# A change to a kernel

A Trainium2 kernel in Tile. Each change is traced through the code before it is run; then its result is given, and at the end why.

## The inputs

From the reference program:

~~~python
D_MODEL = 1024
BATCH = 1
SEQ = 512
DEPTH = 2
N_A = DEPTH // 2
N_B = DEPTH - N_A
N_VRES = max(N_A - 1, 0)
HEAD_DIM = 64
N_HEADS = D_MODEL // HEAD_DIM
D_FF = 4 * D_MODEL
DECAY_LORA = 64
AAA_LORA = 64
MV_LORA = 32
GATE_LORA = 160
Q_BLOCK = 128
N_MOD = 6
NORM_EPS = 1e-6
GN_EPS = 64e-5
L2_EPS = 1e-12
DEPTH_2 = 1
DN_HEADS = 8
DN_HEAD_DIM = 128
DN_WIDTH = DN_HEADS * DN_HEAD_DIM
CONV_K = 5
CHUNK = 64
MLA_HEADS = 8
Q_LORA = 512
KV_LORA = 256
NOPE_DIM = 128
ROPE_DIM = 64
V_DIM = 128
QK_DIM = NOPE_DIM + ROPE_DIM
MLA_WIDTH = MLA_HEADS * V_DIM
ROPE_THETA = 10000.0
N_EXPERTS = 16
CAPACITY_FACTOR = 2
D_EXPERT = 1024
N_BRANCHES = 2
EPS = 1e-6
IN_SPLITS = (3 * DN_WIDTH,
             DN_WIDTH,
             2 * DN_HEADS,
             2 * DN_HEADS,
             Q_LORA,
             KV_LORA,
             ROPE_DIM,
             N_BRANCHES * D_MODEL)
N_IN = sum(IN_SPLITS)
_drawn_inputs = setup_inputs
def setup_inputs(seed=0):
    out = dict(first_inputs(seed))
    for name, value in second_inputs(seed + 1).items():
        if name != "x":
            out[name + "_2"] = value
    return out
def setup_inputs(seed=0):
    import zlib
    import numpy as np
    out = dict(_drawn_inputs(seed))
    spreads = {}
    factors = {'rw_w1': 8.0,
     'rw_w2': 8.0,
     'rw_kk': 5.01,
     'rw_ka': 4.448,
     'rw_lnw': 4.926,
     'rw_lnb': 8.0,
     'kv_norm_g': 8.0,
     'kv_mod_b': 8.0,
     'kv_kg': 8.0,
     'fx_qg': 8.0,
     'final_g': 2.766,
     'b_mod_2': 3.941,
     'g_mix_2': 5.59,
     'a_log_2': 2.767,
     'dn_o_gain_2': 7.481,
     'q_gain_2': 8.0,
     'w_uq_2': 4.487,
     'kv_gain_2': 8.0,
     'g_ffn_2': 4.936}
    for name, (base, spread) in spreads.items():
        noise = np.random.default_rng([zlib.crc32(name.encode()), seed]).standard_normal(out[name].shape)
        drawn = base * np.exp(spread * noise) if base else spread * noise
        out[name] = __import__('jax').numpy.asarray(drawn.astype(out[name].dtype))
    for name, factor in factors.items():
        out[name] = (out[name] * factor).astype(out[name].dtype)
    return out
~~~

## The kernel

This version passes the check below. Parts that the changes do not touch are left out, as marked.

~~~python
import contextlib
import itertools
import numpy as _np
import concourse.bass as bass
import concourse.bacc as _bacc
import concourse.tile as _tile
from concourse import mybir
from concourse.bass_utils import run_bass_kernel_spmd as _run
F32 = mybir.dt.float32
F32R = mybir.dt.float32r
I32 = mybir.dt.int32
AF = mybir.ActivationFunctionType
OP = mybir.AluOpType
AX = mybir.AxisListType
PSUM = bass.MemoryType.PSUM
DRAM = bass.MemoryType.DRAM
D = 1024
T = 512
KT = 8
NF = 23
NS = 24
NG = 12
PL = 2
FI = (1, 1, 0)
# ... lines 25 to 34 stand in the diff
def _consts():
    c = {}
    i = _np.arange(128)
    c["ident"] = _np.eye(128)
    c["ones"] = _np.ones((128, 128))
    s, t = (i % 64)[:, None], _np.arange(64)[None, :]
    c["gmask"] = _np.concatenate([s < t, s <= t], 1)
    s1 = _np.tile((_np.arange(512) % 64 != 0)[None], (128, 1))
    for nh in (1, 2):
        hs, sl = _np.zeros((128, 2, 32)), _np.zeros((128, 8, nh))
        for hd in range(nh):
            for a in range(2):
                for b in (0, 16):
                    hs[hd * 64:hd * 64 + 128 // nh, a, nh * a + hd + b] = 1
                    for j in range(4):
                        sl[32 * j + nh * a + hd + b, 4 * a + j, hd] = 1
        c[f"hsum{nh}"], c[f"hsel{nh}"] = hs.reshape(128, 64), sl.reshape(128, 8 * nh)
    c["part"] = _np.stack([i % 32 >= 16, _np.where(i % 32 < 16, 1, -1)], 1)
    s2 = _np.concatenate([_np.zeros((128, 384)), _np.where(i[None, :] <= i[:, None], 0.0, -1e30)], 1)
    c["bo2"] = i[:, None] // 64 == _np.arange(2)[None]
    c["modsel"] = (i[:, None] % 32 == i[None, :] % 32) * 1.0
    c["le"] = i[:, None] <= i[None, :]
    c["lt"] = i[:, None] < i[None, :]
    c["ge"] = i[:, None] >= i[None, :]
    c["gt"] = i[:, None] > i[None, :]
    c["qscale"] = _np.where(i[:, None] % 16 == 0, 128.0 ** -0.5, 1.0)
    c["invf"] = (10000.0 ** (-(i % 32) / 32.0))[:, None]
    rot = _np.zeros((128, 128))
    for m in range(128):
        rot[m + 32 if m % 64 < 32 else m - 32, m] = -1.0 if m % 64 < 32 else 1.0
    c["rot"] = rot
    c["iota64"] = _np.tile(_np.arange(1, 65)[None], (128, 1))
    vals = [1e-6, 64e-5, 4e-6, 1e-12]
    c["eps"] = _np.tile(_np.array(vals)[None], (128, 1))
    out, off, o = [], {}, 0
    for k in _LASTING + [k for k in c if k not in _LASTING]:
        v = c[k].astype(_np.float32)
        out.append(v)
        off[k] = (o, v.shape[1])
        o += v.shape[1]
    masks = _np.stack([s1, s2]).astype(_np.float32)
    return _np.ascontiguousarray(_np.concatenate(out, 1)), off, masks
_LASTING = ["ident", "ones", "modsel", "iota64", "eps"]
_COLS = [
    ("c", 8), ("c_2", 8), ("mod_b", 96), ("norm_mix_g", 16), ("norm_mlp_g", 16),
# ... lines 80 to 99 left out
class K:
    def __init__(self, tc, nc, A, coff, poff):
        self.tc, self.nc, self.A = tc, nc, A
# ... lines 103 to 106 left out
        self.loads = []
# ... lines 108 to 111 left out
    def s(self, dt=F32, shape=None):
        if self.fs:
            return self.fp.tile([128, 512], dt, name=self.nm("f"), tag="f")
        return self.sp.tile([128, 512] if shape is None else shape, dt, name=self.nm("s"), tag="s")
    def psr(self):
        return self.bank("b")
    def ps(self):
        return self.bank("f" if self.fb else "b")
# ... lines 120 to 136 left out
    def wsplit(self, src, shape, lo_eng=None):
# ... lines 138 to 141 left out
        for sl, ap in src:
            self.loads.append(nc.sync.dma_start(raw[:, :, sl], ap).ins)
# ... lines 144 to 163 left out
    def dense_fm(self, W, h, n0, n1, use, kt0=0):
        self.dense_cols(W, h, [[(c, min(128, n1 - c))] for c in range(n0, n1, 128)], use, kt0)
    def dense_cols(self, W, h, tiles, use, kt0=0, pre=(), first=0):
# ... lines 167 to 170 left out
        for n, (m0, m1) in enumerate(zip(m0s, m0s[1:])):
            grp = tiles[m0:m1]
            runs, ms, o = [], [], 0
            for t in grp:
                ms.append((o, sum(w for _, w in t)))
# ... lines 176 to 181 left out
            late = m0 and self.hold
# ... lines 183 to 193 left out
            pts = [self.ps() for _ in ms]
# ... lines 195 to 200 left out
            for i, pt in enumerate(pts):
                use(m0 + i, pt)
    def dense_tm(self, W, h, n0, n1, use):
        self.dense_tmc(W, h, [[(c, 512)] for c in range(n0, n1, 512)], use)
    def dense_tmc(self, W, h, blocks, use):
# ... lines 206 to 208 left out
        for cb, runs in enumerate(blocks):
            pts = [self.ps() for _ in range(4)]
            ks = self.wel // 512
            for k0 in range(0, nk, ks):
                src, o = [], 0
                kn = min(ks, nk - k0)
                for c, cw in runs:
                    src.append((slice(o, o + cw), W[k0 * 128:(k0 + kn) * 128, c:c + cw].rearrange("(k p) n -> p k n", p=128)))
                    o += cw
                hi, lo = self.wsplit(src, [128, kn, w])
                for k in range(kn):
                    for tt in range(4):
                        a, b = h[k0 + k]
                        at, bt = a[:, tt * 128:tt * 128 + 128], b[:, tt * 128:tt * 128 + 128]
                        nc.tensor.matmul(pts[tt][:, :w], at, hi[:, k], start=(k0 + k == 0), stop=False)
                        nc.tensor.matmul(pts[tt][:, :w], at, lo[:, k], start=False, stop=False)
                        nc.tensor.matmul(pts[tt][:, :w], bt, hi[:, k], start=False, stop=(k0 + k == nk - 1))
            for tt in range(4):
                use(cb, tt, pts[tt])
    def headsum(self, pss, sqs, a, nh):
        for j, sq in enumerate(sqs):
            self.nc.tensor.matmul(pss[32 * j:32 * j + 32], self.cst(f"hsum{nh}")[:, a * 32:a * 32 + 32], sq,
                                  start=(a == 0), stop=(a == 1), skip_group_check=True)
# ... lines 232 to 250 left out
    def mod_setup(self):
        nc = self.nc
        self.crep = {}
        for n in ("c", "c_2"):
            ca = self.mp.tile([128, 8], F32, name=self.nm("ca"))
            nc.scalar.activation(ca, self.col(n, 0, 8), AF.Silu)
# ... lines 257 to 259 left out
    def mod_gen(self, jobs):
        nc = self.nc
        steps = [(job, hb, kh, j) for job in jobs for hb in range(2) for kh in range(2) for j in (0, 2)]
        def load(i):
            (_, W, v, _, _), hb, kh, j = steps[i]
            raw = self.mq.tile([128, 2, 512], F32, name=self.nm("mr"), tag="mr", bufs=4)
            r0, c0 = kh * 512 + j * 128, v * 1024 + hb * 512
            nc.sync.dma_start(raw, W[r0:r0 + 256, c0:c0 + 512].rearrange("(k p) n -> p k n", p=128))
            return raw
        held = [load(i) for i in range(3)]
        for i, ((cn, W, v, bias, out), hb, kh, j) in enumerate(steps):
            if i + 3 < len(steps):
                held.append(load(i + 3))
# ... lines 273 to 277 left out
            for d in range(2):
                q = slice(32 * (j + d), 32 * (j + d) + 32)
                nc.tensor.matmul(pt[q], self.crep[cn][:, kh * 4 + j + d, :], raw[:, d],
                                 start=(kh == 0), stop=(kh == 1), skip_group_check=True)
# ... lines 282 to 290 left out
    def mod_vgen(self, jobs):
        nc = self.nc
        steps = [(job, hb, k) for job in jobs for hb in range(2) for k in range(0, 8, 2)]
        def load(i):
            (_, W, v, _, _), hb, k = steps[i]
            raw = self.mq.tile([128, 2, 512], F32, name=self.nm("mr"), tag="mr", bufs=4)
            c0 = v * 1024 + hb * 512
            nc.sync.dma_start(raw, W[k * 128:k * 128 + 256, c0:c0 + 512].rearrange("(k p) n -> p k n", p=128))
            return raw
        held = [load(i) for i in range(3)]
        for i, ((cn, W, v, bias, out), hb, k) in enumerate(steps):
            if i + 3 < len(steps):
                held.append(load(i + 3))
# ... lines 304 to 306 left out
            for d in range(2):
                c = self.crep[cn][:, k + d, 0:1]
# ... lines 309 to 312 left out
            if hb and k == 6:
                pt = self.bank("m")
                a3 = acc.rearrange("p h (m i) -> p (h m) i", i=128)
                for j in range(4):
                    q = slice(32 * j, 32 * j + 32)
                    nc.tensor.matmul(pt[q, 0:256], self.cst("ones")[:, 0:32], a3[:, :, q], start=True, stop=True,
                                     skip_group_check=True)
# ... lines 320 to 330 left out
    def sumsq(self, xT, w=None):
        nc = self.nc
        accs, terms = [], []
        for k, x in enumerate(xT):
            sq = self.s()
            if k == len(xT) - PL and w is None:
                self.norm_table()
            if w is None:
# ... lines 339 to 374 left out
    def norm_mod(self, xT, rstd, G, sh, new=None):
        nc = self.nc
        out, ts, hs = [], [], []
        for k in range(len(xT) + 2):
            if k < len(xT):
                t = self.s()
                nc.vector.scalar_tensor_tensor(t, xT[k], G[:, k:k + 1], rstd, op0=OP.mult, op1=OP.mult)
# ... lines 382 to 402 left out
    def mod_pgen(self, job):
        nc = self.nc
        cn, W, v, bias, out = job
        held = []
        for i in range(8):
            r0, c0 = i % 4 * 256, v * 1024 + i // 4 * 512
            raw = self.s(), self.s()
            for d in range(2):
                nc.sync.dma_start(raw[d], W[r0 + d * 128:r0 + d * 128 + 128, c0:c0 + 512])
# ... lines 412 to 414 left out
        for i in range(8):
            raw, pt = held.pop(0), pts[i // 4]
            for d in range(2):
                g = 2 * (i % 2) + d
                nc.tensor.matmul(pt[32 * g:32 * g + 32], self.crep[cn][:, 2 * (i % 4) + d, :], raw[d], start=(i % 4 < 2),
                                 stop=(i % 4 > 1), skip_group_check=True)
            yield
        po = self.ps()
        for i, pt in enumerate(pts):
            tp = self.s()
            nc.vector.transpose(tp, pt)
            nc.tensor.matmul(po[:, i * 16:i * 16 + 16], self.cst("modsel"), tp[:, 0:512:32], start=(i == 0), stop=(i == 1),
                             skip_group_check=True)
# ... lines 428 to 431 left out
    def rwkv(self, x_dram, G, sh, gt, xT):
        nc, tc, A = self.nc, self.tc, self.A
# ... lines 434 to 437 left out
        for k in range(KT):
            t = self.s()
            nc.vector.scalar_tensor_tensor(t, xT[k], G[:, k:k + 1], rstd, op0=OP.mult, op1=OP.mult)
# ... lines 441 to 457 left out
        for k in range(KT):
            xw, xa = mix(1, k), mix(4, k)
            nc.tensor.matmul(pwa[0:64], wa[:, k, 0:64], xw, start=(k == 0), stop=(k == 7), skip_group_check=True)
            nc.tensor.matmul(pwa[64:128], wa[:, k, 64:128], xa, start=(k == 0), stop=(k == 7), skip_group_check=True)
# ... lines 462 to 501 left out
        V = [[None, None] for _ in range(4)]
# ... lines 503 to 536 left out
        AR = [[None, None] for _ in range(8)]
        BK = [[None, None] for _ in range(8)]
        pbon = self.ps()
        held = []
# ... lines 541 to 545 left out
        def sum_bonus(p, prod):
            for tt in range(4):
                nc.tensor.matmul(pbon[:, tt * 16 + 2 * p:tt * 16 + 2 * p + 2], prod[:, tt * 128:tt * 128 + 128],
                                 self.cst("bo2"), start=(p == 0 and tt == 0), stop=(p == 7 and tt == 3),
                                 skip_group_check=True)
        def make_r(p, pt):
# ... lines 552 to 556 left out
            W = self.wp.tile([128, 8, 65], F32, name=self.nm("W"), tag="w65")
# ... lines 558 to 595 left out
        with tc.tile_pool(name="rwb", bufs=2, side="right", reuse_waits="tile") as bp:
# ... lines 597 to 604 left out
            def prepare(hf):
# ... lines 606 to 609 left out
                for p in range(8):
# ... lines 611 to 614 left out
                    for ci in range(4):
                        cs = slice(ci * 128, ci * 128 + 128)
                        for hd in range(2):
                            q = slice(hd * 64, hd * 64 + 64)
                            nc.tensor.matmul(pts[hd][:, cs], bk[q, cs], ar[q, cs], start=(ci == 0), stop=(ci == 3),
                                             skip_group_check=True)
# ... lines 621 to 682 left out
                for ub in range(0, 32, 16):
                    pt = self.ps()
                    for u in range(16):
                        for q0, q1 in qs:
                            nc.tensor.matmul(pt[q1, u * 32:u * 32 + 32], GBh[q0, ub + u, 32:64], TT[q0, ub + u],
                                             start=(u == 0), stop=(u == 15), skip_group_check=True)
# ... lines 689 to 691 left out
                    for u in range(16):
                        for q0, q1 in qs:
                            nc.tensor.matmul(pt[q0, u * 32:u * 32 + 32], W1[q1, ub + u], GBh[q1, ub + u, 32:64],
                                             start=(u == 0), stop=(u == 15), skip_group_check=True)
# ... lines 696 to 714 left out
            GH = []
# ... lines 716 to 751 left out
            step = lambda n, m: [next(z, None) for z in [gt8] * n + [bn8] * m]
            pr1 = prepare(1)
            with self.behind(100000, slots=False):
                next(pr1)
# ... lines 756 to 761 left out
            for c in range(8):
                hf, ci = c // 4, c % 4
                if c == 4:
                    with tc.issue_after(self.last_pe()), self.behind(0, slots=False):
# ... lines 766 to 775 left out
                for g in range(2):
                    zy[g] = self.ps()
                    for hh in range(8):
                        for o, cx in ((0, ca), (64, cr)):
                            nc.tensor.matmul(zy[g][o:o + 64, hs[hh]], X[hf][8 * g + hh][:, cx], sv[g][:, hs[hh]],
                                             start=(hh == 0), stop=(hh == 7 and o == 0), skip_group_check=True)
# ... lines 782 to 791 left out
                for hh in range(8):
                    for g in range(2):
                        nc.tensor.matmul(pu[g][0:64, hs[hh]], GB[hf][gq[g], hh * 4 + ci, 0:64], z[g][gq[g], hs[hh]],
                                         start=(hh == 0), stop=(hh == 7), skip_group_check=True)
# ... lines 796 to 799 left out
                if c < 7:
                    pn = self.ps()
                    for hh in range(8):
                        o = ci * 128 + (hh % 2) * 64
                        for g in range(2):
                            nc.tensor.matmul(pn[gq[g], hs[hh]], BKt[hf][(8 * g + hh) // 2][:, o:o + 64], sv[g][:, hs[hh]],
                                             start=(hh == 0), stop=(hh == 7), skip_group_check=True)
# ... lines 807 to 809 left out
                for hh in range(8):
                    for g in range(2):
                        nc.tensor.matmul(zy[g][64:128, hs[hh]], GB[hf][gq[g], hh * 4 + ci, 64:128], us[g][gq[g], hs[hh]],
                                         start=False, stop=(hh == 7), skip_group_check=True)
# ... lines 814 to 820 left out
                if c > 3:
                    with tc.issue_after(mid), self.behind(150, slots=False):
# ... lines 823 to 837 left out
        for p in range(8):
# ... lines 839 to 842 left out
            G, H = GH[p]
            nc.vector.scalar_tensor_tensor(G, pa, self.col("rw_lnw", p), G, op0=OP.mult, op1=OP.mult)
            nc.vector.tensor_tensor(G, G, H, op=OP.add)
            z.append(self.split(G, lo_eng=nc.gpsimd if p % 4 else nc.vector))
# ... lines 847 to 854 left out
        next(self.rest)
        self.dense_cols(A["rw_wo"], z, [[(c, 128)] for c in range(0, D, 128)], use_o, pre=pre, first=1)
        return xo
    def mlp(self, xT, G, sh, gt, up, down, sp, fill, pre=(), prime=None):
# ... lines 859 to 862 left out
        h = self.norm_mod(xT, rstd, G, sh)
# ... lines 864 to 887 left out
        held = [score(u) for u in units[:ahead]]
# ... lines 889 to 893 left out
    def fox(self, xT, Gkv, shkv, G, sh, gt):
        nc, tc, A = self.nc, self.tc, self.A
# ... lines 896 to 906 left out
        if FI[1]:
            with self.behind(50, slots=False):
                next(self.rest)
# ... lines 910 to 944 left out
        on = self.s()
# ... lines 946 to 955 left out
        V = [[None, None] for _ in range(4)]
# ... lines 957 to 960 left out
        h = self.norm_mod(xT, rstd, G, sh)
# ... lines 962 to 978 left out
        def gate(p):
            with self.behind(50, slots=False):
# ... lines 981 to 1028 left out
        def finish(u, L):
# ... lines 1030 to 1045 left out
            for sb in range(qt + 1):
                nc.tensor.matmul(po[p][q, qt * 128:N], V[sb][hh // 8][:, vs], t[:, sb * 128:sb * 128 + 128],
                                 start=(sb == 0 and qt == 0), stop=(sb == qt), skip_group_check=True)
# ... lines 1049 to 1058 left out
        if FI[2]:
            next(self.rest)
# ... lines 1061 to 1083 left out
    def behind(self, by=1000000, slots=True):
# ... lines 1085 to 1087 left out
        self.fs, self.fb = slots, True
# ... lines 1089 to 1091 left out
    def run(self, gen):
        for _ in gen:
            pass
    def dense_gen(self, chunks, ps, los):
# ... lines 1096 to 1109 left out
        for i, (W, kt0, nk, tiles, h, use, tm) in enumerate(chunks):
            hi, lo = nxt
            h = h() if callable(h) else h
            if tm:
                wd = sum(w for _, w in tiles[0])
                outs = [(hi, lo, [(a[:, tt * 128:tt * 128 + 128], b[:, tt * 128:tt * 128 + 128]) for a, b in h], tt, 128, wd) for tt in range(4)]
            else:
                outs, o = [], 0
                for j, t in enumerate(tiles):
                    w = sum(w for _, w in t)
# ... lines 1120 to 1133 left out
    def fm_chunks(self, W, cols, h, use, nk=8, kt0=0, per=1):
# ... lines 1135 to 1138 left out
    def dn_gates(self, pt):
        nc, A = self.nc, self.A
# ... lines 1141 to 1143 left out
        T = lambda n: self.mp.tile([128, 4, 16], F32, name=n, bufs=1)
        B, Gm, w, e, l, sm = (T(n) for n in ("gB", "gG", "gw", "ge", "gl", "gs"))
# ... lines 1146 to 1152 left out
        nc.scalar.activation(B, v[:, :, 0:16], AF.Tanh, scale=0.5)
        nc.vector.tensor_tensor(Gm, v[:, :, 16:32], rep[:, 1:2].to_broadcast([128, 4, 16]), op=OP.add)
        nc.vector.tensor_scalar(B, B, 0.5, 0.5, op0=OP.mult, op1=OP.add)
# ... lines 1156 to 1169 left out
        for a, b in (("le", "ge"), ("gt", "lt"), ("ones", "ones")):
            pt = self.ps()
            for d, mk in enumerate((a, b)):
                nc.tensor.matmul(pt[:, 0:64].rearrange("p (t h) -> p t h", h=16)[:, :, d * 8:d * 8 + 8], self.cst(mk),
                                 Gm[:, :, d * 8:d * 8 + 8], start=(d == 0), stop=True, skip_group_check=True)
# ... lines 1175 to 1180 left out
        nc.vector.tensor_scalar(nB, B, -1.0, None, op0=OP.mult)
        nc.vector.tensor_tensor(BL, B, EL, op=OP.mult)
        return dict(B=B, G=Gm, EG=EG, ET=ET, nEG=nEG, nB=nB, BL=BL)
    def tri_inverse2(self, bp, UB):
# ... lines 1185 to 1216 left out
        for u in range(16):
            for x, y, o in xy:
                nc.tensor.matmul(pt[Q[y], u * 32:u * 32 + 32], UB[Q[x], o + u, Q[y]], T1[Q[x], o + u],
                                 start=(u == 0), stop=(u == 15), skip_group_check=True)
# ... lines 1221 to 1223 left out
        for u in range(16):
            for x, y, o in xy:
                nc.tensor.matmul(pt[Q[x], u * 32:u * 32 + 32], W1[Q[y], u], UB[Q[y], o + u, Q[y]],
                                 start=(u == 0), stop=(u == 15), skip_group_check=True)
# ... lines 1228 to 1234 left out
        H = [slice(0, 64), slice(64, 128)]
# ... lines 1236 to 1240 left out
        for ub in (0, 8):
            pt = self.ps()
            for u in range(8):
                for x, y, o in xy:
                    nc.tensor.matmul(pt[x, u * 64:u * 64 + 64], UB[x, o + ub + u, x], idn[x, x],
                                     start=(u == 0), stop=(u == 7), skip_group_check=True)
            nc.scalar.activation(T2[:, ub:ub + 8], pair(pt), AF.Copy)
        yield 0.7
        for ub in (0, 8):
            pt = self.ps()
            for u in range(8):
                for x, y, o in xy:
                    nc.tensor.matmul(pt[y, u * 64:u * 64 + 64], UB[x, o + ub + u, y], T2[x, ub + u],
                                     start=(u == 0), stop=(u == 7), skip_group_check=True)
            nc.vector.tensor_copy(W2[:, ub:ub + 8], pair(pt))
        yield 0.7
        for ub in (0, 8):
            pt = self.ps()
            for u in range(8):
                for x, y, o in xy:
                    nc.tensor.matmul(pt[x, u * 64:u * 64 + 64], W2[y, ub + u], UB[y, o + ub + u, y],
                                     start=(u == 0), stop=(u == 7), skip_group_check=True)
# ... lines 1263 to 1282 left out
    def dn_group(self, bp, tiles, gi, gs, Zs, out):
# ... lines 1284 to 1320 left out
        for i in range(4):
# ... lines 1322 to 1327 left out
            for d in range(2):
# ... lines 1329 to 1331 left out
                for c, cs in enumerate(csl):
                    nc.scalar.activation(bm[:, cs], self.cst(incl), AF.Copy, scale=gs["G"][:, c, dh:dh + 1])
                pe = self.ps()
                for cs in csl:
                    nc.tensor.matmul(pe[:, cs], self.cst(A), bm[:, cs], start=(cs.start == 0), stop=True, skip_group_check=True)
# ... lines 1337 to 1342 left out
            for cs in csl:
                nc.tensor.matmul(pk[:, cs], kT[i][:, cs], kT[i][:, cs], start=(cs.start == 0), stop=True, skip_group_check=True)
                nc.tensor.matmul(pq[:, cs], kT[i][:, cs], qT[i][:, cs], start=(cs.start == 0), stop=True, skip_group_check=True)
# ... lines 1346 to 1361 left out
        for st in range(4):
            cc = (st, 3 - st)
            Z, pz = [None, None], [None, None]
            if st > 0:
                pk, pq = [self.ps(), self.ps()], [None, None]
                for d in range(2):
                    for i in range(4):
                        nc.tensor.matmul(pk[d][:, hsl[i]], kT[i][:, csl[cc[d]]], S[d][:, hsl[i]], start=(i == 0), stop=True, skip_group_check=True)
# ... lines 1370 to 1372 left out
                for d in range(2):
                    c = cc[d]
                    pq = self.ps()
                    for i in range(4):
                        nc.tensor.matmul(pq[:, hsl[i]], qT[i][:, csl[c]], S[d][:, hsl[i]], start=(i == 0), stop=True, skip_group_check=True)
                    if O[c] is None:
# ... lines 1379 to 1386 left out
            for d in range(2):
                c = cc[d]
                pz = self.ps()
                for i in range(4):
                    nc.tensor.matmul(pz[:, hsl[i]], UB[:, d * 16 + i * 4 + c, :], V[i][:, csl[c]] if st == 0 else Z[d][:, hsl[i]],
                                     start=(i == 0), stop=True, skip_group_check=True)
# ... lines 1393 to 1396 left out
                for i in range(4):
                    nc.scalar.activation(VN[d][:, hsl[i]], pz[:, hsl[i]], AF.Copy, scale=col(gs["B"], c, d, i))
            yield 1.5
            if st < 3:
                for d in range(2):
                    c = cc[d]
                    pn = self.ps()
                    for i in range(4):
                        nc.tensor.matmul(pn[:, hsl[i]], KTk[i][:, csl[c]], VS[d][:, hsl[i]], start=(i == 0), stop=True, skip_group_check=True)
# ... lines 1406 to 1412 left out
            for d in range(2):
                c = cc[d]
                po = self.ps()
                for i in range(4):
                    nc.tensor.matmul(po[:, hsl[i]], IN[d][i][:, csl[c]], VN[d][:, hsl[i]], start=(i == 0), stop=True, skip_group_check=True)
                if O[c] is None:
# ... lines 1419 to 1446 left out
    def mixer(self, H, bpm):
        nc, tc, A = self.nc, self.tc, self.A
# ... lines 1449 to 1453 left out
        W = A["w_in_2"]
# ... lines 1455 to 1498 left out
        with self.behind(2000000, slots=False):
# ... lines 1500 to 1503 left out
            for _ in range(62):
                next(gen)
# ... lines 1506 to 1517 left out
        self.open_slots(SL)
# ... lines 1519 to 1544 left out
    def rope(self, x, cs, sn, rows=128):
        nc = self.nc
        q = slice(0, rows)
        pr = self.ps()
        nc.tensor.matmul(pr[q], self.cst("rot")[q, q], x[q], start=True, stop=True)
        t = self.s()
        nc.vector.tensor_tensor(t[q], pr[q], sn[q], op=OP.mult)
        nc.gpsimd.tensor_tensor(x[q], x[q], cs[q], op=OP.mult)
        nc.gpsimd.tensor_tensor(x[q], x[q], t[q], op=OP.add)
    def mla_gen(self, cks, H, out):
        nc, A = self.nc, self.A
# ... lines 1556 to 1583 left out
        Qd, Kt, V = [None] * 12, [], [[None] * 4 for _ in range(2)]
# ... lines 1585 to 1614 left out
        W, wu, wk = A["w_in_2"], A["w_uq_2"], A["w_ukv_2"]
# ... lines 1616 to 1627 left out
        def load(h):
            if h < 8:
                if h % 2 == 0:
                    QR[h // 2] = self.fetch(Qd[8 + h // 2])
                r = QR[h // 2]
                a = self.s(F32R)
                q = [slice(0, 64), slice(64, 128)][::1 - 2 * (h % 2)]
                nc.scalar.activation(a[q[0]], r[q[0]], AF.Copy)
                nc.gpsimd.tensor_tensor(a[q[1]], r[q[0]], a[q[0]].bitcast(F32), op=OP.subtract)
                QK[h] = self.split(self.fetch(Qd[h]), lo_eng=nc.gpsimd) + (a, q[0]) + self.split(Kt[h], lo_eng=nc.vector)
                Kt[h] = None
        def score(u):
            h, qt = u
            if h == 0 and qt == 0:
                load(0)
            if qt == 0:
                load(h + 1)
# ... lines 1645 to 1664 left out
        def finish(u, L):
# ... lines 1666 to 1679 left out
            for sb in range(4):
                nc.tensor.matmul(po[0][:, dq], V[h // 4][sb][:, o:o + 128], t[:, sb * 128:sb * 128 + 128],
                                 start=(sb == 0 and qt == 0), stop=(sb == 3), skip_group_check=True)
# ... lines 1683 to 1690 left out
        held = [score(u) for u in units[:3]]
# ... lines 1692 to 1698 left out
    def route(self, xT, G, sh, meanwhile):
        nc, A = self.nc, self.A
# ... lines 1701 to 1707 left out
        with self.behind(0, slots=False):
# ... lines 1709 to 1712 left out
            nc.vector.tensor_tensor(wg[:, :, 0:16], wr, bc(G), op=OP.mult)
# ... lines 1714 to 1719 left out
        for k in range(KT):
# ... lines 1721 to 1725 left out
            nc.tensor.matmul(p4[j:j + 32], wg[:, k], xT[k], start=(k < 4), stop=False, skip_group_check=True)
            nc.tensor.matmul(p4[j:j + 32], w1, sq, start=False, stop=(k > 3), skip_group_check=True)
# ... lines 1728 to 1730 left out
        for tt in range(4):
            nc.tensor.matmul(pl[:, tt * 32:tt * 32 + 32], l4[:, tt * 128:tt * 128 + 128], self.cst("modsel")[:, 0:32],
                             start=(tt == 0), stop=(tt == 3), skip_group_check=True)
# ... lines 1734 to 1763 left out
        for t, a in zip((sel, cnt), pos):
# ... lines 1765 to 1767 left out
            v = pp[:, 0:64].rearrange("p (t e) -> p t e", e=16)
            if t is sel:
                nc.scalar.activation(a, v, AF.Copy)
            else:
                nc.vector.tensor_tensor(a, v, pos[0], op=OP.mult)
        return aff, pos[1]
    def experts(self, ring, xT, gain, sh, gt):
        nc, tc, A = self.nc, self.tc, self.A
        idn = self.cst("ident")
        ht = []
        def token_major(rs):
            for tt in range(4):
                row = []
                for b in range(2):
                    pt = self.ps()
                    for j in range(4):
                        nc.tensor.transpose(pt[:, j * 128:j * 128 + 128], xT[4 * b + j][:, tt * 128:tt * 128 + 128], idn)
                    t, hi, lo = self.s(), self.s(F32R), self.s(F32R)
                    nc.scalar.activation(t, pt, AF.Copy, scale=rs[:, tt:tt + 1])
                    nc.scalar.activation(hi, t, AF.Copy)
                    nc.gpsimd.tensor_tensor(lo, t, hi.bitcast(F32), op=OP.subtract)
                    row.append((hi, lo))
                ht.append(row)
        aff, pos = self.route(xT, gain, sh, token_major)
        iot = self.cst("iota64")
        XE, OH = [[None] * 4 for _ in range(4)], [[None] * 2 for _ in range(4)]
        OT = [None] * 8
        def hots(hp):
            for tt in range(4):
                if tt % 2 == 0:
                    OH[hp][tt // 2] = self.s(F32R)
                o = (tt % 2) * 256
                nc.vector.tensor_tensor(OH[hp][tt // 2][:, o:o + 256].rearrange("p (e s) -> p e s", s=64),
                                        pos[:, tt, 4 * hp:4 * hp + 4].unsqueeze(2).to_broadcast([128, 4, 64]),
                                        iot.unsqueeze(1).to_broadcast([128, 4, 64]), op=OP.is_equal)
        def gather(hp, f):
            pt = self.ps()[:, 0:256]
            fs = slice((f % 4) * 128, (f % 4) * 128 + 128)
            for tt in range(4):
                hi, lo = ht[tt][f // 4]
                oh = OH[hp][tt // 2][:, (tt % 2) * 256:(tt % 2) * 256 + 256]
                nc.tensor.matmul(pt, hi[:, fs], oh, start=(tt == 0), stop=False)
                nc.tensor.matmul(pt, lo[:, fs], oh, start=False, stop=(tt == 3))
            if f % 2 == 0:
                XE[hp][f // 2] = self.s()
# ... lines 1813 to 1824 stand in the diff
            nc.vector.tensor_tensor(h.rearrange("p (t e s) -> p t e s", e=2, s=64),
                                    pos[:, :, 2 * pr:2 * pr + 2].unsqueeze(3).to_broadcast([128, 4, 2, 64]),
                                    iot.unsqueeze(1).unsqueeze(1).to_broadcast([128, 4, 2, 64]), op=OP.is_equal)
            pt, pg = self.ps(), self.ps()
            for tt in range(4):
                nc.tensor.transpose(pt[:, tt * 128:tt * 128 + 128], h4[:, tt], idn)
            for tt in range(4):
                nc.tensor.matmul(pg[:, 0:16], h4[:, tt], aff[:, tt], start=(tt == 0), stop=(tt == 3))
            OT[pr] = self.s(F32R)
            nc.scalar.activation(OT[pr], pt, AF.Copy)
            for e in range(2):
                q = slice(64 * e, 64 * e + 64)
                nc.vector.tensor_copy(gate[q, pr:pr + 1], pg[q, 2 * pr + e:2 * pr + e + 1])
        def rest():
            for fs, hps in ((range(8), (1,)), (range(4), (2, 3)), (range(4, 8), (2, 3))):
                for hp in hps:
                    if fs[0] == 0:
                        hots(hp)
                    for f in fs:
                        gather(hp, f)
                        yield
                    if fs[-1] == 7:
                        OH[hp] = None
            del ht[:]
        pieces = rest()
        hots(0)
        for f in range(GA):
# ... lines 1852 to 1881 stand in the diff
                t = self.s()
                nc.scalar.activation(t, pt, AF.Copy)
                HT.append(t)
            def down(pt, w, k):
                for i in range(len(w[0])):
                    for e in range(2):
                        q = slice(64 * e, 64 * e + 64)
                        o = ((k + i) % 4) * 128 + 64 * e
                        n = w[e][i].shape[-1]
                        last = nc.tensor.matmul(pt[q, :n], HT[(k + i) // 4][:, o:o + 64], w[e][i], start=(k + i == 0), stop=(k + i == 7),
                                                skip_group_check=True)
                return last
            def add(py, ms):
                n = 128 * len(ms)
                hi, lo = self.s(F32R), self.s(F32R)
                nc.scalar.activation(hi[:, :n], py[:, :n], AF.Copy, scale=gate[:, pr:pr + 1])
                nc.vector.scalar_tensor_tensor(lo[:, :n], py[:, :n], gate[:, pr:pr + 1], hi[:, :n].bitcast(F32), op0=OP.mult, op1=OP.subtract)
                for j, m in enumerate(ms):
                    js = slice(j * 128, j * 128 + 128)
                    pt = self.ps()
                    nc.tensor.matmul(pt, hi[:, js], OT[pr], start=True, stop=False)
                    nc.tensor.matmul(pt, lo[:, js], OT[pr], start=False, stop=True)
                    nc.vector.scalar_tensor_tensor(xT[m], pt, gt[:, m:m + 1], xT[m], op0=OP.mult, op1=OP.add)
            def square(m, add_to=None):
                sq = self.s()
                nc.scalar.activation(sq, xT[m], AF.Square)
                if add_to is not None:
                    nc.vector.tensor_tensor(sq, sq, add_to, op=OP.add)
                return sq
            if pr % 2:
                XE[hp] = None
            W = A["w_down_2"]
# ... lines 1914 to 1920 stand in the diff
                    next(pieces, None)
                for n in range(2):
                    add(Yp[n], range(4 * n, 4 * n + 4))
            else:
                self.ln_exp()
                pss = self.ps()
                sq = left = None
                for m0, m1 in zip(CUT, CUT[1:]):
# ... lines 1929 to 1939 stand in the diff
                            for m in left[1]:
                                sq = square(m, sq)
                            left = None
                    left = py, range(m0, m1)
                for m in range(m0 - 1, 8):
                    with tc.issue_after(last.ins):
                        nc.tensor.matmul(pss, self.cst("ones"), sq, start=(m < m0), stop=(m == 7))
                    if m < m0:
                        add(*left)
                    if m < 7:
                        sq = square(m + 1)
        return pss
    def begin(self, st, slots=66):
        tc, nc = self.tc, self.nc
        self.cp = st.enter_context(tc.tile_pool(name="cp", bufs=1))
        self.mpm = tc.tile_pool(name="mp", bufs=1)
        self.mp = self.mpm.__enter__()
        n0, n1 = sum(self.coff[n][1] for n in _LASTING), sum(w for _, w in self.coff.values())
        self.C = self.cp.tile([128, n0], F32, name="C")
        self.C2 = self.mp.tile([128, n1 - n0], F32, name="C2")
        nc.scalar.dma_start(self.C, self.A["C"][:, :n0])
        nc.scalar.dma_start(self.C2, self.A["C"][:, n0:])
        nP = sum(n for _, n in _COLS) + len(_HEADS)
        self.P = self.mp.tile([128, nP], F32, name="P")
        nc.scalar.dma_start(self.P, self.A["P"])
        self.dp = st.enter_context(tc.tile_pool(name="dp", bufs=1, space=DRAM))
        self.open_psum(b=5, f=2, m=1)
        self.open_mq()
        self.open_slots(slots)
    def open_mq(self):
        self.mqm = self.tc.tile_pool(name=self.nm("mq"), bufs=1, side="right", reuse_waits="tile")
        self.mq = self.mqm.__enter__()
    def open_psum(self, **bufs):
        self.pb = bufs
        self.ppm = self.tc.tile_pool(name=self.nm("pp"), bufs=1, space=PSUM, reuse_waits="tile")
        self.pp = self.ppm.__enter__()
    def close_psum(self):
        self.ppm.__exit__(None, None, None)
    def bank(self, tag):
        return self.pp.tile([128, 512], F32, name=self.nm("ps" + tag), tag=tag, bufs=self.pb[tag])
    def open_slots(self, slots):
        self.scm = self.tc.tile_pool(name=self.nm("sp"), bufs=slots, reuse_waits="tile")
        self.sp = self.scm.__enter__()
    def close_slots(self):
        self.scm.__exit__(None, None, None)
# ... lines 1985 to 1992 left out
    def mods(self, cn, W, b, vs, M):
        return [(cn, W, v, self.col(b[0], b[1] + v * 8, 8), M[:, v]) for v in vs]
    def last_pe(self):
        return next(i for i in reversed(self.nc.cur_bb.bb.instructions) if i.engine == mybir.EngineType.PE)
    def spare(self, n):
        traced = self.nc.cur_bb.bb.instructions
        eng = mybir.EngineType.PE if self.done < 32 else mybir.EngineType.DVE
        last = next(i for i in reversed(traced) if i.engine == eng)
        m = min(n, self.ahead)
        self.ahead -= m
        with self.behind(50, slots=False), self.tc.issue_after(last):
            for _ in range(n - m):
                self.done += 1
                next(self.rest, None)
    def fill(self, n):
        self.ahead += n - 1
        with self.tc.issue_after(self.last_pe()):
            for _ in range(n):
                next(self.rest)
# ... lines 2012 to 2014 left out
    def program(self, out):
        tc, nc, A, col = self.tc, self.nc, self.A, self.col
        with contextlib.ExitStack() as st:
# ... lines 2018 to 2022 left out
            m0, m1, m2 = ("mod_b", 0), ("mod_b", 48), ("b_mod_2", 0)
            xT = self.load_x(A["xT"])
            self.run(self.mod_gen(self.mods("c", A["mod_w"][0], m0, (1, 0), M0)))
            G = self.gain(col("norm_mix_g", 0, 8), M0[:, 1])
            early = self.mods("c", A["mod_w"][0], m0, (2, 4, 3, 5), M0)
            late = (self.mods("c", A["kv_mod_w"], ("kv_mod_b", 0), (1, 0), MK)
                    + self.mods("c", A["mod_w"][1], m1, (1, 0, 2, 4, 3, 5), M1))
# ... lines 2030 to 2034 left out
            xT = self.rwkv(A["xT"], G, M0[:, 0], lambda: self.affine(M0[:, 2], 1.0, 1.0), xT)
            self.need(4)
            G = self.gain(col("norm_mlp_g", 0, 8), M0[:, 4])
            def ahead():
                self.pre = [self.wsplit_slots(A["kv_w"])]
                if FI[1]:
                    next(self.rest)
            xT = self.mlp(xT, G, M0[:, 3], self.affine(M0[:, 5], 1.0, 1.0), A["mlp_up"][0], A["mlp_down"][0], SM[0], FI[0], prime=ahead)
            self.need(12)
            Gk = self.gain(col("kv_norm_g", 0, 8), MK[:, 1])
            G = self.gain(col("norm_mix_g", 8, 8), M1[:, 1])
            xT = self.fox(xT, Gk, MK[:, 0], G, M1[:, 0], self.affine(M1[:, 2], 1.0, 1.0))
            G = self.gain(col("norm_mlp_g", 8, 8), M1[:, 4])
            xT = self.mlp(xT, G, M1[:, 3], self.affine(M1[:, 5], 1.0, 1.0), A["mlp_up"][1], A["mlp_down"][1], SM[1], FI[2], self.pre)
# ... lines 2049 to 2057 left out
            G = self.gain(col("g_mix_2", 0, 8), M2[:, 1])
            nc.vector.tensor_tensor(G, G, col("final_g", 0, 8), op=OP.mult)
            r1, r2 = self.rstd_twice(xT, col("final_g", 0, 8))
            new = lambda: self.fp.tile([128, 512], F32R, name=self.nm("f"), tag="f")
            h = self.norm_mod(xT, r2, G, M2[:, 0], new)
# ... lines 2063 to 2067 left out
            H = [h]
            del h
            Gf = self.gain(col("g_ffn_2", 0, 8), M2[:, 4])
            gl = self.cp.tile([128, 8], F32, name="gl")
            nc.vector.tensor_copy(gl, col("g_final_2", 0, 8))
            mh = self.mixer(H, bpm)
            xT = self.load_x(xd)
            gt = self.affine(M2[:, 2], 0.5, 0.0)
            def use_o(m, pt):
                nc.vector.scalar_tensor_tensor(xT[m], pt, gt[:, m:m + 1], xT[m], op0=OP.mult, op1=OP.add)
            self.dense_fm(A["w_out_2"], mh, 0, D, use_o)
            del mh
            self.close_weights()
            fpm.__exit__(None, None, None)
            rms = [tc.tile_pool(name=f"ring{i}", bufs=n, side="right", reuse_waits="tile") for i, n in enumerate((RR - RE, RE)) if n]
            rgs = [m.__enter__() for m in rms]
            pools = itertools.cycle([rgs[-1]] * RE + [rgs[0]] * (RR - RE))
            ring = lambda: next(pools).tile([128, 2, 1024], F32, name=self.nm("rg"), tag="rg")
            rstd = self.rstd_of(self.experts(ring, xT, Gf, M2[:, 3], M2[:, 5]))
            for k in range(KT):
                nc.vector.scalar_tensor_tensor(xT[k], xT[k], gl[:, k:k + 1], rstd, op0=OP.mult, op1=OP.mult)
                nc.sync.dma_start(out[k * 128:k * 128 + 128], xT[k])
            for m in rms[::-1]:
                m.__exit__(None, None, None)
            self.close_slots()
            self.mpm.__exit__(None, None, None)
            self.close_psum()
    def load_x(self, ap):
        out = []
        for k in range(KT):
            x = self.s()
            self.nc.sync.dma_start(x, ap[k * 128:k * 128 + 128])
            out.append(x)
        return out
_DEV = [
    ("mod_w", "mod_w", None), ("kv_mod_w", "kv_mod_w", None), ("mlp_up", "mlp_up", None), ("mlp_down", "mlp_down", None),
    ("kv_w", "kv_w", None), ("pos", "positions_2", None),
    ("a_log_2", "a_log_2", "row"), ("dt_bias_2", "dt_bias_2", "row"),
] + [(n, n, 0) for n in (
    "rw_wr", "rw_wk", "rw_wv", "rw_wo", "rw_w1", "rw_w2", "rw_a1", "rw_a2", "rw_g1", "rw_g2", "fx_wqg", "fx_wo", "w_mod_2",
    "w_in_2", "w_uq_2", "w_ukv_2", "w_o_dn_2", "w_o_mla_2", "w_out_2", "w_router_2", "w_gate_2", "w_up_2", "w_down_2")]
def kernel(**inputs):
    arrays = {}
    C, coff, arrays["masks"] = _consts()
    P, poff = _pcols(inputs)
    arrays["C"], arrays["P"] = C, P
    arrays["xT"] = _np.ascontiguousarray(_np.asarray(inputs["x"])[0].T)
# ... lines 2115 to 2121 stand in the diff
        A[n] = nc.dram_tensor(nm, a.shape, mybir.dt.from_np(a.dtype), kind="ExternalInput").ap()
        feed[nm] = a
    out = nc.dram_tensor("out_0_dram", (D, T), F32, kind="ExternalOutput").ap()
    with _tile.TileContext(nc) as tc:
        K(tc, nc, A, coff, poff).program(out)
    nc.finalize()
    r = _run(nc, [feed], core_ids=[0])
    return _np.ascontiguousarray(r.results[0]["out_0_dram"].T)[None]
~~~

## The check

Each version is built for the chip and then run in the instruction-level simulator with its race detector on. The run must end, and the outputs must be finite and agree with the reference within bounds. A version can fail by a data race, a semaphore race, a deadlock, NaN or inf, wrong values, a read of memory that it has not written, or a refusal by the build. The simulator fills memory that was never written with NaN and refuses most reads of bytes that still belong to an earlier tile. Tile gives a tile its slot at its first write; tiles of one tag take their slots in the order in which the code first writes them, while other ready work may be reordered; a deadlock over slots is found when the kernel is built.

## Change 1, to the kernel above

~~~diff
--- before.py
+++ after.py
@@ -25,10 +25,9 @@
 CUT = (0, 4, 6, 8)
 LE = (0, 3, 4, 5)
 RR = 16
-RE = 5
-RO = 1
-SL = 38
-GA = 2
+RE = 8
+SL = 42
+GA = 4
 GA_ = (0, 0, 0, 0, 2, 2, 1, 0)
 GB_ = (0, 0, 0, 0, 2, 2, 2, 2)
 SM = (1, 1)
@@ -1813,12 +1812,12 @@
             nc.scalar.activation(XE[hp][f // 2][:, (f % 2) * 256:(f % 2) * 256 + 256], pt, AF.Identity,
                                  scale=gain[:, f:f + 1], bias=sh[:, f:f + 1])
         gate = self.mp.tile([128, 8], F32, name="gate", bufs=1)
-        def load(W, e, k0):
-            w = ring()
+        def load(W, e, k0, kn, c0, cn):
+            w = ring().rearrange("p a n -> p (a n)")[:, :kn * cn].rearrange("p (k n) -> p k n", n=cn)
             with tc.issue_after(between.pop(0)) if between else contextlib.nullcontext():
-                nc.sync.dma_start(w, W[e, k0 * 128:k0 * 128 + 256].rearrange("(k p) n -> p k n", p=128))
+                nc.sync.dma_start(w, W[e, k0 * 128:(k0 + kn) * 128, c0:c0 + cn].rearrange("(k p) n -> p k n", p=128))
             return w
-        between = self.loads[-8:][RO:][:RE]
+        between = self.loads[-14:][:RE]
         def slots(pr):
             h = self.s()
             h4 = h.rearrange("p (t c) -> p t c", c=128)
@@ -1852,30 +1851,29 @@
             gather(0, f)
         for pr in range(8):
             hp = pr // 2
-            G = [self.ps() for _ in range(2)]
-            U = [self.ps() for _ in range(2)]
-            for W, B in ((A["w_gate_2"], G), (A["w_up_2"], U)):
-                for k0 in range(0, 8, 2):
-                    w = [load(W, 2 * pr + e, k0) for e in range(2)]
-                    for k in range(2):
-                        for n in range(2):
+            HT = []
+            for n in range(2):
+                G, U = self.ps(), self.ps()
+                for W, B in ((A["w_gate_2"], G), (A["w_up_2"], U)):
+                    for k0 in (0, 4):
+                        w = [load(W, 2 * pr + e, k0, 4, n * 512, 512) for e in range(2)]
+                        for k in range(k0, k0 + 4):
                             for e in range(2):
                                 q = slice(64 * e, 64 * e + 64)
-                                o = k * 256 + (pr % 2) * 128 + 64 * e
-                                nc.tensor.matmul(B[n][q], XE[hp][k0 // 2][:, o:o + 64], w[e][:, k, n * 512:n * 512 + 512],
-                                                 start=(k0 + k == 0), stop=(k0 + k == 7), skip_group_check=True)
-                    if pr == 0 and B is G and k0 + GA < 8:
-                        for f in (k0 + GA, k0 + GA + 1):
-                            gather(0, f)
-                    if B is U and k0 == 6:
-                        slots(pr)
-                    elif pr or B is U:
-                        next(pieces, None)
-            HT = []
-            for n in range(2):
+                                o = (k % 2) * 256 + (pr % 2) * 128 + 64 * e
+                                nc.tensor.matmul(B[q], XE[hp][k // 2][:, o:o + 64], w[e][:, k - k0],
+                                                 start=(k == 0), stop=(k == 7), skip_group_check=True)
+                        if pr == 0 and n == 0 and B is G:
+                            if k0 == 0:
+                                for f in range(GA, 8):
+                                    gather(0, f)
+                        elif n and B is U and k0:
+                            slots(pr)
+                        else:
+                            next(pieces, None)
                 sg = self.s()
-                nc.scalar.activation(sg, G[n], AF.Silu)
-                nc.vector.tensor_tensor(sg, U[n], sg, op=OP.mult)
+                nc.scalar.activation(sg, G, AF.Silu)
+                nc.vector.tensor_tensor(sg, U, sg, op=OP.mult)
                 pt = self.ps()
                 for j in range(4):
                     nc.tensor.transpose(pt[:, j * 128:j * 128 + 128], sg[:, j * 128:j * 128 + 128], idn)
@@ -1914,7 +1912,7 @@
             if pr < 7:
                 Yp = [self.ps() for _ in range(2)]
                 for k0 in range(0, 8, 2):
-                    w = [load(W, 2 * pr + e, k0) for e in range(2)]
+                    w = [load(W, 2 * pr + e, k0, 2, 0, 1024) for e in range(2)]
                     for k in range(2):
                         for n in range(2):
                             down(Yp[n], [[x[:, k, n * 512:n * 512 + 512]] for x in w], k0 + k)
@@ -1929,11 +1927,8 @@
                     py, n = self.ps(), 128 * (m1 - m0)
                     kn = min(8, 2048 // n)
                     for k0 in range(0, 8, kn):
-                        w = []
-                        for e in range(2):
-                            t = ring().rearrange("p a n -> p (a n)")[:, :kn * n].rearrange("p (k n) -> p k n", n=n)
-                            nc.sync.dma_start(t, W[2 * pr + e, k0 * 128:(k0 + kn) * 128, m0 * 128:m1 * 128].rearrange("(k p) n -> p k n", p=128))
-                            w.append([t[:, k] for k in range(kn)])
+                        w = [load(W, 2 * pr + e, k0, kn, m0 * 128, n) for e in range(2)]
+                        w = [[t[:, k] for k in range(kn)] for t in w]
                         last = down(py, w, k0)
                         if left:
                             add(*left)
@@ -2115,7 +2110,7 @@
     for name, src, i in _DEV:
         a = _np.asarray(inputs[src])
         arrays[name] = _np.ascontiguousarray(a.reshape(1, -1) if i == "row" else a if i is None else a[i])
-    nc = _bacc.Bacc("TRN2", target_bir_lowering=False, num_devices=1)
+    nc = _bacc.Bacc("TRN2", target_bir_lowering=False, num_devices=1, dynamic_dma_scratch_size=1024)
     A, feed = {}, {}
     for n, a in arrays.items():
         nm = f"in_{n}_dram"
~~~

### Trace

1. Hunks in order.
 - Constants: `RE` 5→8, `RO` removed, `SL` 38→42, `GA` 2→4. These touch the split of tag "rg" between two ring pools, the "s" slot count, and the number of early gathers.
 - `load` now takes `kn, c0, cn` and reshapes the ring tile. `between` becomes `self.loads[-14:][:RE]`.
 - The gate/up loop now runs `n` outermost, with two PSUM banks per `n`, four k tiles per load, and gathers, `slots` and `pieces` placed differently.
 - Down loads for `pr < 7` use `load(W, 2 * pr + e, k0, 2, 0, 1024)`.
 - The last expert pair's down loads go through `load` instead of an inline DMA.
 - `Bacc` gets `dynamic_dma_scratch_size=1024`.

2. Is space still enough? A ring tile is 2·1024·4 = 8 KiB per partition. The rings hold (RR−RE)+RE = 8+8 = 16 tiles, 128 KiB, as 11+5 did. Slots go from 38·2 = 76 KiB to 42·2 = 84 KiB, a growth of 8 KiB, both in the mixer, where `self.open_slots(SL)` runs, and in the experts. The Trainium skill (SBUF) gives 224 KiB active and 16 KiB reserved as scratch for software descriptors. If the argument counts bytes per partition, cutting it to 1024 returns 15 KiB. Rings plus slots were 204 KiB, so the rest was at most 4 KiB under 208. Now it is 212 plus at most 4, against 223. The margin is about 7 KiB, and the mixer nets minus 7 KiB.

3. Does any DMA need the smaller scratch? That carveout serves DMAs issued from GpSimd. Every printed `dma_start` is on `nc.sync` or `nc.scalar`, and the printed GpSimd work is `tensor_tensor`. The left-out lines could hold a GpSimd DMA; that cannot be settled here.

4. `load` shapes. Gate/up: `[:, :4*512]` is 2048 elements, the whole tile, viewed as [128,4,512]. The source `W[e, k0*128:(k0+4)*128, c0:c0+512]` is rearranged to [128,4,512], with k0 in {0,4} and c0 in {0,512}; the last row is 1024. Down: kn=2, cn=1024, [128,2,1024]. Last pair: cuts 4, 2, 2 give n=512, kn=4 and n=256, kn=8, both 2048. Index `2 * pr + e` reaches 15 of 16 experts. The last-pair `w` becomes `[[t[:, k] for k in range(kn)] for t in w]`, which is what `down` indexes as `w[e][i]`. Each tile is wholly written over what is read. Closed.

5. `between`: could the new `issue_after` edges form a cycle? `self.loads` receives only `nc.sync.dma_start(...).ins`, appended earlier in the trace, and the expert loads are on the same engine. An edge from an earlier traced load to a later one is forward only. The ring tile's wait for former owners of its bytes is another backward-looking dependency. The first eight `load` calls take ring1's eight tiles (`[rgs[-1]] * RE`), matching eight entries. `load` reads `between` as a closure; it is assigned before the first call. By the last pair the list is empty, so routing those loads through `load` adds no edge.

6. Matmul values, pr=0. `for f in range(GA)` gathers f=0..3, writing XE[0][0] and XE[0][1]. n=0, gate, k0=0 reads `XE[hp][k // 2]` for k=0..3, that is tiles 0 and 1. Then `for f in range(GA, 8)` gathers 4..7, filling tiles 2 and 3 before k0=4 reads them. Offset `(k % 2) * 256 + (pr % 2) * 128 + 64 * e` matches the gather's `(f % 2) * 256` and the hp layout of four experts of 64. `w[e][:, k - k0]` runs 0..3. Partial sums: k=0 starts, k=7 stops, for each half q.

7. Does the start flag of e=1 wipe e=0's sum? Output halves are partitions 0:64 and 64:128, two quadrants each. By the Trainium skill (PSUM), a first matmul clears its bank only over the quadrants written. Disjoint quadrants, so both sums stand. The operands are [128,64] and [128,512] with a 512-column fp32 output, exactly one bank.

8. PSUM counts. G and U take two banks per n where four were held before. A gather needs one, `slots` two (pt, pg), the transpose one. A slot is given at first write, in the order G, gathers, U, and so on. Each gather's bank is emptied by its activation, so the demand falls from six to four at `slots`. The `B is G` test compares two distinct tiles. No wait loop here.

9. Are the later XE tiles ready? Pieces total 8+8+8 = 24. pr=0 new: n=0 gate none, up 2; n=1 gate 2, up 1 (k0=4 goes to `slots`); down 4; sum 9. pr=1: 4+3+4 = 11, total 20. pr=2 takes the last four. hp=1 needs pieces 1–8 before pr=2: done within pr=0. hp=2 and hp=3 are used from pr=4 and pr=6. Every XE tile is written before its first read. `slots(pr)` runs once per pr, before `add` uses `OT[pr]` and `gate`.

10. Slots of tag "s", counting each tile until its last access. In pr=1 after piece 13: xT 8, ht 16, XE[0] 4, XE[1] 4, OH[2] 2, XE[2] 2, OH[3] 2, XE[3] 1 = 39. XE[0] must now survive until n=1's up loop, longer than before. Then sg and HT: 41 briefly, then 40. Piece 15 (n=1, gate k0=4) opens XE[3][1]: 41.

11. Does 41 of 42 lock? The next "s" tile in code order is h in `slots`, after n=1 up. That loop needs no new "s" tile: piece 16 writes the second half of an existing XE tile. It frees XE[0], bringing 37; h and OT make 39, then sg and t 40. Piece 17 starts f=4, after the f<4 half of ht has had its last reader, so eight go. pr=0's high is 38, plus add temporaries that are consumed in turn.

12. Cross-check with the old code: piece 13 came after up k0=2, when XE[0] was down to two tiles, giving 8+16+2+4+2+2+2+1 = 37 of 38. The same one-tile margin, so at most one unseen permanent tile fits either version. `SL = 42` covers the rise of four exactly.

13. Ring pressure: two tiles per step from a 16-tile cycle; each pair is consumed before much later pairs, and Tile orders reuse by waits. The same-queue loads merely wait for matmuls already issuable.

14. Weighing: no certain fault. The riskiest new access is the k0=4 read of XE[0][2..3], closed by `for f in range(GA, 8)` placed before it. Remaining doubts are the 41-of-42 slot margin (deadlock) and the scratch size with unseen GpSimd DMAs (build refusal). The forecast is that the version passes.

Verdict before the run: it passes the check (chance of passing: 80 in 100).

### Result

The version passed the check. It also gave the right result on a Trainium2 chip.

## Why change 1 passed

A near version deadlocked:

~~~text
DeadlockException: Deadlock detected!
Tile s3922_19916 (needed by I-19917, InstActivation from kernel.py::1812) is waiting for a slot of tag 's' of pool 'sp3728' (bufs=38); all of that tag's slots are held by s3729_18918, s3730_18920, s3731_18922, s3732_18924, s3733_18926, s3734_18928, s3735_18930, s3736_18932, s3787_19279, s3788_19280, s3791_19290, s3792_19291, s3795_19301, s3796_19302, s3799_19312, s3800_19313, s3803_19323, s3804_19324, s3807_19334, s3808_19335, s3811_19345, s3812_19346, s3815_19356, s3816_19357, s3824_19412, s3827_19433, s3834_19468, s3837_19489, s3846_19540, s3858_19597, s3865_19642, s3883_19727, s3889_19763,  [cut]
[cut]
~~~

From that version to this one:

~~~diff
--- before.py
+++ after.py
@@ -25,7 +25,7 @@
 CUT = (0, 4, 6, 8)
 LE = (0, 3, 4, 5)
-RR = 17
-RE = 9
-SL = 38
+RR = 16
+RE = 8
+SL = 42
 GA = 4
 GA_ = (0, 0, 0, 0, 2, 2, 1, 0)
~~~

The easiest break was slots of tag "s". With `n` outermost, pair 1 reads all four tiles of `XE[0]` until its second half's up loop, so they stay live while `pieces` opens `XE[2]`, `OH[3]` and `XE[3]`.

Deriving the near version's tile names from code order puts s3922 at piece 13: the first write of `XE[3][0]` by the gather's activation. Live then: xT 8, ht 16, `XE[0]` 4, `XE[1]` 4, `OH[2]` 2, `XE[2]` 2, `OH[3]` 2. That is 38, equal to the message's `bufs=38`. The printed holders fit: s3729 to s3736 are xT, sixteen from s3787 to s3816 are ht, and nine more follow before the cut; five are cut.

`XE[0]` goes free only after the `n=1` matmuls. Their banks follow, in tag order, the transposes of an `sg` that itself queues behind s3922 for a slot. Half of ht goes free only after pieces that themselves fill `XE[3]`.

`SL = 42` keeps this version right. Its highest count in code order is 41, at piece 15: those 38, two tiles of `XE[3]`, one of HT. The near diff pays for the slots with one ring tile: 17·8 + 38·2 and 16·8 + 42·2 are both 212 KiB. The message, with the slot rule of the check, decides it.

The trace in hindsight. Steps 10 and 11 decided it: 39 tiles at piece 13, 41 at piece 15. The near message confirms the 39th tile.

Step 12, "The same one-tile margin": 37 at piece 13 is right, but at piece 15 the old code counts 35 with `XE[0]` gone, plus OT, two of HT and a second tile of `XE[3]`: 39 of 38. It runs because the last reads of `HT[0]` need no new slot, so there was no margin. So "covers the rise of four exactly" is false too: the count in code order rises two, 39 to 41.

Step 11, "bringing 37": the f<4 half of ht has its last reader in piece 16, before `slots`, so 41 − 4 − 8 = 29. Its 38 for pr=0 already includes the two `add` temporaries: 36 without them. Step 10, "41 briefly": the transposes end the use of sg before HT is written, so it is 40.

Steps 2 and 3 guessed how the scratch argument counts and rested on left-out lines; the pass settles that the build fits and completes. Step 9's one piece per `k0` in the down loop is printed, and the tile names bear it out.

To carry over. When a loop is reordered so that an operand is read again in a later pass, recount the tag's live tiles at each first write up to that last read, and compare the peak with `bufs`.
